# A change to a kernel

A Trainium2 kernel in raw Bass. Each change is traced through the code before it is run; then its result is given, and at the end why.

## The inputs

From the reference program:

~~~python
D_MODEL = 1024
BATCH = 1
SEQ = 256
DEPTH = 2
CHUNK = 64
Q_BLOCK = 128
ROPE_THETA = 500000.0
NORM_EPS = 1e-6
NEG_INF = -1e30
N_EVEN = (DEPTH + 1) // 2
N_ODD = DEPTH // 2
H_A = 8
Q_LORA = 256
KV_LORA = 128
NOPE_A = 64
ROPE_A = 32
V_A = 64
H_B = 8
DH_B = 64
ROT_B = DH_B // 4
H_IDX = 8
D_IDX = 32
ROT_IDX = D_IDX // 4
TOPK_MAX = 256
EVEN_SPLIT_SIZES = (Q_LORA, KV_LORA, ROPE_A, H_B * DH_B, H_B * DH_B, H_B * DH_B, H_IDX * D_IDX, D_IDX, H_IDX)
IN_EVEN = sum(EVEN_SPLIT_SIZES)
MIX_EVEN = H_A * V_A + H_B * DH_B
H_C = 8
DH_C = 64
ROT_C = DH_C // 4
IN_ODD = 3 * H_C * 2 * DH_C
MIX_ODD = H_C * 2 * DH_C
D_FF = 2816
N_EXP = 8
TOP_E = 2
D_FF_E = 3584
kernel_name = 'hybrid_mla_dsa_diffattn_moe_streaming'
_drawn_inputs = setup_inputs
def setup_inputs(seed: int = 0) -> dict:
    key = jax.random.key(seed)
    keys = jax.random.split(key, 32)
    kl = [keys[i] for i in range(32)]
    f32 = jnp.float32
    def w(i, shape, fan_in):
        return jax.random.normal(kl[i], shape, f32) * fan_in ** -0.5
    def gain(i, shape):
        return 1.0 + 0.02 * jax.random.normal(kl[i], shape, f32)
    E, O = N_EVEN, N_ODD
    return {
        'x': jax.random.normal(kl[0], (BATCH, SEQ, D_MODEL), f32),
        'ev_norm_mix': gain(1, (E, D_MODEL)),
        'ev_w_in': w(2, (E, D_MODEL, IN_EVEN), D_MODEL),
        'ev_g_q_lat': gain(3, (E, Q_LORA)),
        'ev_w_uq': w(4, (E, Q_LORA, H_A * (NOPE_A + ROPE_A)), Q_LORA),
        'ev_g_kv_lat': gain(5, (E, KV_LORA)),
        'ev_w_ukv': w(6, (E, KV_LORA, H_A * (NOPE_A + V_A)), KV_LORA),
        'ev_g_idx_k': gain(7, (E, D_IDX)),
        'ev_w_out': w(8, (E, MIX_EVEN, D_MODEL), MIX_EVEN),
        'ev_norm_ffn': gain(9, (E, D_MODEL)),
        'ev_w_gate': w(10, (E, D_MODEL, D_FF), D_MODEL),
        'ev_w_up': w(11, (E, D_MODEL, D_FF), D_MODEL),
        'ev_w_down': w(12, (E, D_FF, D_MODEL), D_FF),
        'od_norm_mix': gain(13, (O, D_MODEL)),
        'od_w_qkv': w(14, (O, D_MODEL, IN_ODD), D_MODEL),
        'od_lambda_q1': 0.1 * jax.random.normal(kl[15], (O, DH_C), f32),
        'od_lambda_k1': 0.1 * jax.random.normal(kl[16], (O, DH_C), f32),
        'od_lambda_q2': 0.1 * jax.random.normal(kl[17], (O, DH_C), f32),
        'od_lambda_k2': 0.1 * jax.random.normal(kl[18], (O, DH_C), f32),
        'od_g_sub': gain(19, (O, 2 * DH_C)),
        'od_w_out': w(20, (O, MIX_ODD, D_MODEL), MIX_ODD),
        'od_norm_ffn': gain(21, (O, D_MODEL)),
        'od_w_router': w(22, (O, D_MODEL, N_EXP), D_MODEL),
        'od_w_gate_e': w(23, (O, N_EXP, D_MODEL, D_FF_E), D_MODEL),
        'od_w_up_e': w(24, (O, N_EXP, D_MODEL, D_FF_E), D_MODEL),
        'od_w_down_e': w(25, (O, N_EXP, D_FF_E, D_MODEL), D_FF_E),
        'final_norm': gain(26, (D_MODEL,)),
    }
def setup_inputs(seed=0):
    import zlib
    import numpy as np
    out = dict(_drawn_inputs(seed))
    spreads = {}
    factors = {'ev_g_q_lat': 3.838,
     'od_norm_mix': 2.691,
     'final_norm': 22.131,
     'od_lambda_k1': 3.233,
     'od_lambda_k2': 5.143,
     'od_g_sub': 3.308,
     'od_norm_ffn': 3.071}
    for name, (base, spread) in spreads.items():
        noise = np.random.default_rng([zlib.crc32(name.encode()), seed]).standard_normal(out[name].shape)
        drawn = base * np.exp(spread * noise) if base else spread * noise
        out[name] = __import__('jax').numpy.asarray(drawn.astype(out[name].dtype))
    for name, factor in factors.items():
        out[name] = (out[name] * factor).astype(out[name].dtype)
    return out
~~~

## The kernel

This version passes the check below. Parts that the changes do not touch are left out, as marked.

~~~python
import math
from contextlib import ExitStack
import concourse.bass as bass
from concourse import mybir
ALU = mybir.AluOpType
ACT = mybir.ActivationFunctionType
AX = mybir.AxisListType
F32 = mybir.dt.float32
F32R = mybir.dt.float32r
I32 = mybir.dt.int32
U32 = mybir.dt.uint32
P = 128
S, D = 256, 1024
T = S // P
KC = D // P
# ... lines 16 to 19 left out
H = 8
NOPE, ROPE_A, V_A = 64, 32, 64
DH = 64
Q_LORA, KV_LORA = 256, 128
D_IDX = 32
D_FF, D_FF_E, N_EXP = 2816, 3584, 8
IN_EVEN = 2248
C_Q, C_KV, K_ROPE, Q_B, K_B, V_B, Q_I, K_I, W_I = 0, 256, 384, 416, 928, 1440, 1952, 2208, 2240
# ... lines 28 to 32 left out
RAW, HL = 7, 3
TW = 2048
T_UQ, T_UKV, T_OUT0 = 4, 6, 12
IN_TILES = [(0, 1), (2, 3), (5, 7), (8, 9), (10, 11)]
T_FFN = 16
FFN_STEPS = 6
T_QKV = T_FFN + 33
T_OUT1 = T_QKV + 12
# ... lines 41 to 48 left out
LAST = N_EXP - 1
# ... lines 50 to 53 left out
COEF, RECIP_1, HEAD_MS, LAM, NEG_LAM, LAST_MS = 16, 32, 64, 80, 84, 88
G_MIX0, G_QL, G_KV, G_FFN0, G_MIX1, G_SUB, G_FFN1, N_GAINS = 0, 8, 10, 11, 19, 27, 28, 36
K_ID, K_IOTA, K_TRI, K_HID, K_E, N_CONST = 0, 128, 256, 384, 768, 776
# ... lines 57 to 75 left out
def trunk(nc, a):
    x_in, consts_in, rope_in, out = a["x"], a["consts"], a["rope"], a["out"]
    with ExitStack() as ctx:
        base = 16512
        limit = 229368
        def at(name, offset, shape, dt=F32):
            return nc.alloc_sbuf_tensor_at(name, shape, dt, offset=offset).ap()
# ... lines 83 to 91 left out
        def sem(name):
            return ctx.enter_context(nc.semaphore(name))
        raw, _ = sb("raw", [P, RAW, TW])
        w_hi, _ = sb("w_hi", [P, HL, TW], F32R)
        w_lo, _ = sb("w_lo", [P, HL, TW], F32R)
        x, _ = sb("x_sb", [P, T, D])
        xt_hi, xt_at = sb("xt_hi", [P, KC, S], F32R)
        xt_lo, _ = sb("xt_lo", [P, KC, S], F32R)
        z, z_at = sb("z", [P, T, ZW])
        qa, qa_at = sb("qa", [P, T, H, NOPE + ROPE_A])
        ka, ka_at = sb("ka", [P, T, H, NOPE + ROPE_A])
        qk_t, qk_at = sb("qk_t", [P, 2, KC, S])
        idx_t, idx_at = sb("idx_t", [P, 3, S])
        sc, sc_at = sb("sc", [P, 3, 512])
        pr, pr_at = sb("pr", [P, 3, 512])
        pt, _ = sb("pt", [P, 2, 2, P])
        cst, _ = sb("cst", [P, N_CONST])
        rope, _ = sb("rope_sb", [P, T, N_ROT])
        key_mask, _ = sb("key_mask", [P, T, S])
        gains, _ = sb("gains", [P, N_GAINS])
        stat, _ = sb("stat", [P, 96])
        sums, _ = sb("sums", [P, 64])
        peak, _ = sb("peak", [P, 4, 2])
        recip, _ = sb("recip", [P, 8])
        top8, _ = sb("top8", [P, 8])
# ... lines 117 to 129 stand in the diff
        oc_hi = at("oc_hi", qa_at, [P, 4, S], F32R)
        oc_lo = at("oc_lo", qa_at + 4096, [P, 4, S], F32R)
# ... lines 132 to 147 left out
        ident_r = at("ident_r", qa_at + 10240, [P, P], F32R)
# ... lines 149 to 162 left out
        ident = cst[:, K_ID:K_ID + P]
# ... lines 164 to 166 left out
        ones, _ = sb("ones", [P, P])
        ones_r, _ = sb("ones_r", [P, P], F32R)
        tri_r, _ = sb("tri_r", [P, P], F32R)
        iota_1, _ = sb("iota_1", [P, P])
        chose_r, _ = sb("chose_r", [P, T, 8], F32R)
        hidden = [cst[:, K_HID:K_HID + P], cst[:, K_HID + P:K_HID + P + S]]
        B = [nc.alloc_psum_tensor(f"bank{i}", [P, 512], F32).ap() for i in range(8)]
# ... lines 174 to 177 left out
        raw_landed = [sem(f"raw_landed{i}") for i in range(RAW)]
        hi_ready = sem("hi_ready")
        lo_ready = sem("lo_ready")
        tile_used = sem("tile_used")
# ... lines 182 to 195 left out
        o_t = sem("o_t")
        o_filled_hi = sem("o_filled_hi")
# ... lines 198 to 207 stand in the diff
        unit_out = [sem(f"unit_out{q}") for q in range(19)]
        v_step = sem("v_step")
# ... lines 210 to 214 left out
        ix_dots = sem("ix_dots")
        ix_relu = sem("ix_relu")
        ix_sum = sem("ix_sum")
# ... lines 218 to 220 left out
        mixed = sem("mixed")
# ... lines 222 to 224 left out
        o_out = sem("o_out")
# ... lines 226 to 235 left out
        wr_split = sem("wr_split")
# ... lines 237 to 312 left out
        PRE = pre_tiles()
        size_of = [c * w for c, w, _ in PRE]
        def turn_idx(g):
            return (idx_t[:, 0:2, :].rearrange("p c t -> p (c t)"), P, 512) if g == 0 else (idx_t[:, 2, :], P, S)
# ... lines 317 to 323 stand in the diff
        block = ctx.enter_context(nc.Block())
        @block.sync
        def _(sp):
            sp.dma_start(x[:, :, :], x_in[0].rearrange("(b p) d -> p b d", p=P)).then_inc(x_landed, 16)
            for i, (chunks, width, src) in enumerate(PRE):
                if i >= RAW:
                    sp.wait_ge(lo_ready, i - RAW + 1)
                sp.dma_start(slot(raw, i % RAW, chunks, width), src).then_inc(raw_landed[i % RAW], 16)
# ... lines 332 to 368 left out
        def _(act):
            act.dma_start(cst[:, :], consts_in).then_inc(cst_landed, 16)
            act.dma_start(gain_rows[G_MIX0:G_MIX0 + 8, :], a["ev_norm_mix"][0].rearrange("(c p) -> c p", p=P)).then_inc(mix_landed, 16)
            def hi_part(i, size=None):
                size = size_of[i] if size is None else size
                act.wait_ge(raw_landed[i % RAW], 16 * (i // RAW + 1))
# ... lines 375 to 380 stand in the diff
                act.wait_ge(tile_used, j * JOB + g - HL + 1)
                act.activation(w_hi[:, g % HL, :], raw[:, g % RAW, :], ACT.Copy).then_inc(hi_ready, 1)
# ... lines 383 to 390 left out
            def root(c0, n):
                counts["var"] += 1
                act.wait_ge(var_ready, counts["var"])
                act.activation(stat[:, c0:c0 + n], stat[:, c0:c0 + n], ACT.Sqrt).then_inc(root_ready, 1)
# ... lines 395 to 413 left out
            def in_unit(q):
                c0, c1 = IN_COLS[q]
                act.wait_ge(tile_used, IN_TILES[q][1] + 1)
                act.activation(z[:, 0, c0:c1], B[2 * (q % 2)][:, 0:c1 - c0], ACT.Copy, scale=stat[:, 0:1]).then_inc(unit_out[q], 1)
# ... lines 418 to 424 left out
            def fill_o(layer, half, b):
                dst = (xt_hi, ob_hi, oc_hi, ob_hi)[2 * layer + half]
                act.wait_ge(o_t, 4 * layer + 2 * half + b + 1)
                act.activation(dst[:, 0:4, b * P:b * P + P], B[o_bank(half, b)].rearrange("p (c t) -> p c t", c=4), ACT.Copy,
                               scale=gains[:, G_SUB:G_SUB + 1] if layer else 1.0).then_inc(o_filled_hi, 1)
# ... lines 430 to 468 left out
            for q in range(2):
                src = B[4 + 2 * q].rearrange("p (h d) -> p h d", h=4)
# ... lines 471 to 475 left out
            def turn(first, n, dst):
                for g in range(n):
                    if (first + g) % 2 == 0:
                        act.wait_ge(turn_t, first + g + 1)
                        d, parts, width = dst(g)
                        act.activation(d, B[turn_bank(first + g)][0:parts, 0:width], ACT.Copy).then_inc(turn_s, 1)
            turn(0, 2, turn_idx)
            hi_part(9)
# ... lines 484 to 497 stand in the diff
                        nk = P * (i // H % 2 + 1)
# ... lines 499 to 501 left out
                        act.activation(pr[:, i % 3, 0:nk], sc[:, i % 3, 0:nk], ACT.Exp, bias=peak[:, i % 3, 0:1], scale=-1.0,
                                       accum_out=sums[:, i:i + 1]).then_inc(exps, 1)
                    if i >= 2:
                        v = i - 2
                        nk = P * (v // H % 2 + 1)
# ... lines 507 to 509 left out
                        act.activation(pt[:, v % 2].rearrange("p k q -> p (k q)")[:, 0:nk], B[6][:, 0:nk], ACT.Copy)\
# ... lines 511 to 536 stand in the diff
                    u = 4 * H + n
                    if i < H:
                        nk = P * (i // 4 + 1)
# ... lines 540 to 546 left out
                    if i >= 2:
                        v = u - 2
                        nk = P * ((i - 2) // 4 + 1)
                        act.wait_ge(probs_t, v + 1)
                        act.wait_ge(pv, v - 1)
# ... lines 552 to 566 stand in the diff
            fill_o(0, 1, 0)
            hi_part(T_FFN)
# ... lines 569 to 574 left out
            act.activation(ones_r, ones, ACT.Copy).then_inc(wr_split, 1)
# ... lines 576 to 621 left out
            turn(16, 2, lambda g: turn_c(0, 1, g))
            hi_part(T_QKV + 7)
# ... lines 624 to 667 stand in the diff
            fill_block(0, lambda c: G_FFN1 + c)
# ... lines 669 to 756 left out
        def _(pool):
# ... lines 758 to 793 left out
            def rotate_unit(k):
                c0 = QKV_COLS[k]
                pool.wait_ge(unit_out[11 + k], 2)
# ... lines 797 to 813 stand in the diff
                .then_inc(late_landed, 16)
            pool.dma_start(gain_row, a["od_norm_ffn"].to_broadcast([P, D])).then_inc(gain_row_landed, 16)
# ... lines 816 to 828 left out
        def _(dve):
            steps = [0]
            def link(ins):
                steps[0] += 1
                ins.then_inc(v_step, 1)
                dve.wait_ge(v_step, steps[0])
            def lo_part(i):
                size = size_of[i]
# ... lines 837 to 842 stand in the diff
                dve.tensor_tensor(w_lo[:, g % HL, :], raw[:, g % RAW, :], w_hi[:, g % HL, :].bitcast(F32), ALU.subtract)\
                   .then_inc(lo_ready, 1)
            counts = {"squares": 0, "root": 0, "chunks": 0, "inverse": 0}
            def inverse_root(c0, n, squared, scale=1.0):
                counts["squares"] += squared
                dve.wait_ge(squares, counts["squares"])
                dve.tensor_scalar(stat[:, c0:c0 + n], stat[:, c0:c0 + n], scale, EPS, ALU.mult, ALU.add).then_inc(var_ready, 1)
                counts["root"] += 1
                dve.wait_ge(root_ready, counts["root"])
# ... lines 852 to 868 left out
            def in_unit(q):
                c0, c1 = IN_COLS[q]
                dve.wait_ge(tile_used, IN_TILES[q][1] + 1)
                dve.tensor_scalar(z[:, 1, c0:c1], B[2 * (q % 2) + 1][:, 0:c1 - c0], stat[:, 1:2], None, ALU.mult)\
                   .then_inc(unit_out[q], 1)
# ... lines 874 to 881 left out
            def fill_o(layer, half, b):
                hi, dst = ((xt_hi, xt_lo), (ob_hi, ob_lo), (oc_hi, oc_lo), (ob_hi, ob_lo))[2 * layer + half]
                hi, dst = hi[:, 0:4, b * P:b * P + P].bitcast(F32), dst[:, 0:4, b * P:b * P + P]
                src = B[o_bank(half, b)].rearrange("p (c t) -> p c t", c=4)
                dve.wait_ge(o_filled_hi, 4 * layer + 2 * half + b + 1)
                if layer:
                    dve.scalar_tensor_tensor(dst, src, gains[:, G_SUB:G_SUB + 1], hi, ALU.mult, ALU.subtract).then_inc(o_filled_lo, 1)
                else:
                    dve.tensor_tensor(dst, src, hi, ALU.subtract).then_inc(o_filled_lo, 1)
# ... lines 891 to 912 left out
            def turn(first, n, dst):
                for g in range(n):
                    if (first + g) % 2:
                        dve.wait_ge(turn_t, first + g + 1)
                        d, parts, width = dst(g)
                        dve.tensor_copy(d, B[turn_bank(first + g)][0:parts, 0:width]).then_inc(turn_v, 1)
# ... lines 919 to 963 left out
            dve.wait_ge(tile_used, T_UKV + 1)
            for q in range(2):
                src = B[5 + 2 * q].rearrange("p (h d) -> p h d", h=4)
                dve.tensor_scalar(ka[:, 1, 4 * q:4 * q + 4, 0:NOPE], src[:, :, 0:NOPE], stat[:, 11:12], None, ALU.mult)\
                   .then_inc(unit_out[7 + q], 1)
                dve.tensor_scalar(z[:, 1, V_MLA + 256 * q:V_MLA + 256 * q + 256].rearrange("p (h d) -> p h d", h=4),
                                  src[:, :, NOPE:], stat[:, 11:12], None, ALU.mult).then_inc(unit_out[7 + q], 1)
            lo_part(8)
            turn(0, 2, turn_idx)
# ... lines 973 to 980 stand in the diff
                for s in range(2):
# ... lines 982 to 992 stand in the diff
                link(dve.max(top8[:, :], work))
                link(dve.match_replace(work, top8[:, :], work, TAKEN))
                if i % H == TOP_K // 8 - 1:
                    link(dve.tensor_scalar(work, work, TAKEN / 2, NEG, ALU.is_gt, ALU.mult))
            def leave_even(g):
                dst = o_a[:, g] if g < 2 else z[:, g - 2, Q_B:K_B]
                link(dve.reciprocal(recip[:, 0:8], sums[:, H * g:H * g + H]))
                dve.tensor_tensor(dst.rearrange("p (h d) -> p h d", h=H), B[7][:, :].rearrange("p (h d) -> p h d", h=H),
                                  recip[:, 0:8].unsqueeze(2).to_broadcast([P, H, DH]), ALU.mult).then_inc(o_out, 1)
            def attend_even(beside):
                for i in range(4 * H + 3):
                    if i < 4 * H:
                        b, nk = i // H % 2, P * (i // H % 2 + 1)
# ... lines 1006 to 1013 left out
                    if i >= 3 and (i - 3) % H == H - 1:
# ... lines 1015 to 1048 stand in the diff
            add_out(0, 0)
            fill_block(0, lambda c: G_FFN0 + c)
            add_out(0, 1)
# ... lines 1052 to 1055 left out
            def add_down(n, tiles):
                for half in range(2):
                    dve.wait_ge(tile_used, T_FFN + tiles[min(half, len(tiles) - 1)] + 1)
                    for b in range(T):
# ... lines 1060 to 1062 left out
                        part = x[:, b, 512 * half:512 * half + 512]
# ... lines 1064 to 1128 left out
            def attend_odd(half, beside):
                for i in range(H + 3):
                    n = H * half + i
                    u = 4 * H + n
                    if i < H:
                        b, nk = i // 4, P * (i // 4 + 1)
                        dve.wait_ge(scores, u + 1)
                        dve.wait_ge(exps, u - 2)
                        for c in range(2):
                            t = dve.tensor_tensor_reduce(sc[:, u % 3, c * S:c * S + nk], B[4 + c][:, 0:nk], hidden[b],
                                                         -DH ** -0.5, 3e38, ALU.add, ALU.min, peak[:, u % 3, c:c + 1])
# ... lines 1140 to 1160 stand in the diff
                dve.reciprocal(mean, mean).then_inc(inv_ready, 1)
                counts["inverse"] += 1
                dve.wait_ge(inv_ready, counts["inverse"])
                for g in range(g0, g0 + n):
                    o = z[:, g % 2, 512 * (g // 2):512 * (g // 2) + 512].rearrange("p (h d) -> p h d", h=4)
                    dve.scalar_tensor_tensor(o, o, 1.0 - LAMBDA_INIT,
                                             stat[:, HEAD_MS + 4 * g:HEAD_MS + 4 * g + 4].unsqueeze(2).to_broadcast([P, 4, 2 * DH]),
                                             ALU.mult, ALU.mult).then_inc(o_normed, 1)
# ... lines 1169 to 1185 stand in the diff
            lo_part(T_OUT1)
            dve.wait_ge(rows_cleared, 16 * (COLS + 1))
# ... lines 1188 to 1202 stand in the diff
            head_norm(3, 1)
            lo_part(T_OUT1 + 3)
            fill_o(1, 1, 1)
            dve.tensor_scalar(iota_1, iota, 1.0, None, ALU.add).then_inc(iota_ready, 1)
            dve.wait_ge(wr_split, 4)
            dve.tensor_tensor(wr_lo[:, :, :], wr[:, :, :], wr_hi[:, :, :].bitcast(F32), ALU.subtract).then_inc(wr_split_lo, 1)
# ... lines 1209 to 1399 left out
        def _(pe):
# ... lines 1401 to 1434 left out
            def in_half(q, half):
                tile, (c0, c1) = IN_TILES[q][half], IN_COLS[q]
                width = c1 - c0
                pe.wait_ge(hi_ready, tile + 1)
                for b in range(T):
                    for c in range(4):
                        kc = 4 * half + c
# ... lines 1442 to 1455 stand in the diff
                pe.wait_ge(o_filled_lo, 4 * layer + 2 * half + b + 1)
                pe.wait_ge(hi_ready, tile + 1)
# ... lines 1458 to 1464 stand in the diff
                if b == 1:
                    m.then_inc(tile_used, 1)
                elif half == 1:
                    m.then_inc(out_done, 1)
                yield
# ... lines 1470 to 1475 stand in the diff
                        pe.wait_ge(hi_ready, tile + k + 1)
                        for c in range(4):
# ... lines 1478 to 1481 left out
                        pe.wait_ge(lo_ready, tile + k + 1)
# ... lines 1483 to 1485 left out
                        if b == 1:
                            m.then_inc(tile_used, 1)
# ... lines 1488 to 1490 left out
            def qkv_half(k, half):
                tile = T_QKV + 2 * k + half
                pe.wait_ge(hi_ready, tile + 1)
                for b in range(T):
                    for c in range(4):
# ... lines 1496 to 1509 stand in the diff
            pe.wait_ge(gains_ready, 1)
            pe.wait_ge(x_landed, 16)
# ... lines 1512 to 1515 left out
            pe.transpose(B[7][:, 0:N_GAINS], gain_rows[:, :], ident[0:N_GAINS, 0:N_GAINS]).then_inc(gains_t, 1)
            all_of(in_half(1, 0))
            pe.wait_ge(unit_out[0], 2)
# ... lines 1519 to 1543 left out
            def turn(first, n, source, parts=P):
                for g in range(n):
                    G = first + g
                    if 4 <= G < 10:
                        pe.wait_ge(turn_v if G % 2 else turn_s, (G - 4) // 2 + 1)
                    elif G in (12, 13, 20, 21):
                        pe.wait_ge(turn_v if G % 2 else turn_s, (G - 2) // 2 + 1)
                    for k, ap in enumerate(source(g)):
                        m = pe.transpose(B[turn_bank(G)][0:parts, k * P:k * P + P], ap, ident)
                    m.then_inc(turn_t, 1)
            def heads_a(g):
                src = (qa, ka)[g // 4]
                return [src[:, b, h, :] for h in (2 * (g % 4), 2 * (g % 4) + 1) for b in range(T)]
# ... lines 1557 to 1562 stand in the diff
            pe.wait_ge(rot_ready, 1)
            for q in (7, 8):
# ... lines 1565 to 1592 stand in the diff
                        b, h, nk = i // H % 2, i % H, P * (i // H % 2 + 1)
# ... lines 1594 to 1625 left out
            def fill_o(layer, half, b):
                pe.wait_ge(o_normed if layer else o_out, 2 * half + b + 1)
                if layer:
                    o = z[:, b, 512 * half:512 * half + 512]
                else:
                    o = o_a[:, b, :] if half == 0 else z[:, b, Q_B:K_B]
                for c in range(4):
                    m = pe.transpose(B[o_bank(half, b)][:, c * P:c * P + P], o[:, c * P:c * P + P], ident)
                m.then_inc(o_t, 1)
            def out0_first():
                for b in range(T):
                    for q in range(2):
# ... lines 1638 to 1652 stand in the diff
                    fill_o(0, 0, 1)
# ... lines 1654 to 1660 stand in the diff
            all_of(out_half(0, 1, 0, 0))
            fill_o(0, 1, 1)
# ... lines 1663 to 1753 left out
            def attend_odd(half, beside):
                for i in range(H + 3):
# ... lines 1756 to 1771 left out
                    if i >= 3:
                        v, b, h = u - 3, (i - 3) // 4, 4 * half + (i - 3) % 4
                        pe.wait_ge(probs_out, v + 1)
                        if (i - 3) % 4 == 0:
                            pe.wait_ge(o_out, 4 + 2 * half + b)
                        for k in range(b + 1):
                            m = pe.matmul(B[7][:, 2 * DH * (h % 4):2 * DH * (h % 4) + 2 * DH], pt[:, v % 2, k, :],
                                          z[:, k, 2 * D + 2 * DH * h:2 * D + 2 * DH * h + 2 * DH], start=(k == 0), stop=(k == b))
# ... lines 1780 to 1809 stand in the diff
                for b in range(T):
                    for q in range(2):
                        yield from out_half(1, 0, b, q)
# ... lines 1813 to 1831 stand in the diff
            all_of(out_half(1, 1, 0, 1))
# ... lines 1833 to 1995 left out
~~~

## The check

Each version is built for the chip and then run in the instruction-level simulator with its race detector on. The run must end, and the outputs must be finite and agree with the reference within bounds. A version can fail by a data race, a semaphore race, a deadlock, NaN or inf, wrong values, a read of memory that it has not written, or a refusal by the build. The simulator fills memory that was never written with NaN and refuses most reads of bytes that still belong to an earlier tile.

## Change 1, to the kernel above

~~~diff
--- before.py
+++ after.py
@@ -117,13 +117,14 @@
         over, _ = sb("over", [P, 5], I32)
         rows, _ = sb("rows", [P, 4 * T], U32)
         slot_rows = nc.dram_tensor("slot_rows", [SLOTS, D], F32, kind="Internal").ap()
+        ix_b1 = [at("ix_b1_0", ka_at, [P, 512]), at("ix_b1_1", ka_at + 4096, [P, 512])]
         xn = at("xn", z_at + 16384, [P, T, D])
         sg = at("sg", z_at, [P, T, 512])
         hh = at("hh", z_at + 4096, [P, T, 512])
         lat_hi = at("lat_hi", qk_at, [P, 3, S], F32R)
         lat_lo = at("lat_lo", qk_at + 3072, [P, 3, S], F32R)
-        qb_t = at("qb_t", xt_at + 4096, [P, 4, S])
-        kb_t = at("kb_t", xt_at + 12288, [P, 4, S])
+        qb_t = [at("qb_t0", ka_at, [P, 2, S]), at("qb_t1", ka_at + 2048, [P, 2, S])]
+        kb_t = [at("kb_t0", ka_at + 4096, [P, 2, S]), at("kb_t1", idx_at, [P, 2, S])]
         ob_hi = at("ob_hi", qk_at, [P, 4, S], F32R)
         ob_lo = at("ob_lo", qk_at + 4096, [P, 4, S], F32R)
         rope_tmp = at("rope_tmp", ka_at + 2048, [P, 2, 2 * T * H * DH // 8])
@@ -198,10 +199,7 @@
         o_filled_lo = sem("o_filled_lo")
         out_done = sem("out_done")
         last_down = sem("last_down")
-        coef_ready = sem("coef_ready")
         o_normed = sem("o_normed")
-        weighed = sem("weighed")
-        o_squares = sem("o_squares")
         x_added = sem("x_added")
         p_step = sem("p_step")
         qk_roped = sem("qk_roped")
@@ -317,7 +315,7 @@
         def turn_a(g):
             return qk_t[0:NOPE + ROPE_A, g // 4, 2 * (g % 4):2 * (g % 4) + 2, :].rearrange("p c t -> p (c t)"), NOPE + ROPE_A, 512
         def turn_b(g):
-            return (qb_t, kb_t)[g // 2][:, 2 * (g % 2):2 * (g % 2) + 2, :].rearrange("p c t -> p (c t)"), P, 512
+            return (qb_t, kb_t)[g // 2][g % 2].rearrange("p c t -> p (c t)"), P, 512
         def turn_c(half, qk, pair):
             h = 4 * half + 2 * pair
             return qk_t[:, qk, h:h + 2, :].rearrange("p c t -> p (c t)"), P, 512
@@ -375,6 +373,23 @@
                 if i >= HL:
                     act.wait_ge(tile_used, i - HL + 1)
                 act.activation(w_hi[:, i % HL, 0:size], raw[:, i % RAW, 0:size], ACT.Copy).then_inc(hi_ready, 1)
+            def hi_piece(i, c):
+                n = size_of[i] // 4
+                if c == 0:
+                    act.wait_ge(raw_landed[i % RAW], 16 * (i // RAW + 1))
+                    act.wait_ge(tile_used, i - HL + 1)
+                part = act.activation(w_hi[:, i % HL, n * c:n * c + n], raw[:, i % RAW, n * c:n * c + n], ACT.Copy)
+                if c == 3:
+                    part.then_inc(hi_ready, 1)
+            def hi_pieces(i, plan):
+                for tile, first in plan:
+                    if first <= i < first + 4:
+                        hi_piece(tile, i - first)
+            def hi_halves(i, plan):
+                for tile, first in plan:
+                    if first <= i < first + 2:
+                        hi_piece(tile, 2 * (i - first))
+                        hi_piece(tile, 2 * (i - first) + 1)
             def job_hi(j, i):
                 g = T_MOE + i
                 act.wait_ge(raw_landed[g % RAW], j * (16 * JOB // RAW) + 16 * (g // RAW + 1))
@@ -484,14 +499,19 @@
             in_unit(2)
             turn(2, 8, turn_a)
             hi_part(10)
-            for k in range(8):
+            def dots_relu(k):
                 act.wait_ge(ix_dots, k + 1)
-                if k >= 3:
-                    act.wait_ge(ix_sum, 2 * (k - 2))
-                n = 2 * P * (k // 4 + 1)
-                act.activation(sc[:, k % 3, 0:n], B[4 + k % 4][:, 0:n], ACT.Relu, scale=(H * D_IDX) ** -0.5).then_inc(ix_relu, 1)
-                if k == 5:
-                    hi_part(11)
+                if k < 4:
+                    if k == 3:
+                        act.wait_ge(ix_sum, 2)
+                    dst, src = sc[:, k % 3, 0:2 * P], B[4 + k][:, 0:2 * P]
+                else:
+                    if k >= 6:
+                        act.wait_ge(ix_sum, 2 * (k - 1))
+                    dst, src = ix_b1[k % 2], B[k % 2]
+                act.activation(dst, src, ACT.Relu, scale=(H * D_IDX) ** -0.5).then_inc(ix_relu, 1)
+            for k in range(4):
+                dots_relu(k)
             def attend_even(beside):
                 for i in range(4 * H + 2):
                     if i < 4 * H:
@@ -511,26 +531,22 @@
                            .then_inc(probs_out, 1)
                     beside(i)
             def beside_even(i):
-                if i == 1:
+                if i < 4:
+                    dots_relu(4 + i)
+                elif i == 4:
                     in_unit(3)
-                elif i == 2:
-                    hi_part(T_OUT0)
-                elif i == 8:
-                    hi_part(T_OUT0 + 1)
+                elif i == 12:
+                    act.wait_ge(ix_sum, 2 * H)
+                    turn(10, 2, turn_b)
                 elif i == 13:
-                    in_unit(4)
-                elif i == 14:
-                    turn(10, 2, turn_b)
-                elif i == 15:
                     turn(12, 2, lambda g: turn_b(g + 2))
                 elif i == 16:
+                    in_unit(4)
+                elif i == 17:
                     fill_o(0, 0, 0)
-                elif i == 17:
-                    hi_part(T_OUT0 + 2)
                 elif i == 21:
                     fill_o(0, 0, 1)
-                elif i == 29:
-                    hi_part(T_OUT0 + 3)
+                hi_pieces(i, [(11, 5), (T_OUT0, 9), (T_OUT0 + 1, 13), (T_OUT0 + 2, 18), (T_OUT0 + 3, 28)])
             def attend_odd(half, beside):
                 for i in range(H + 2):
                     n = H * half + i
@@ -552,15 +568,6 @@
                         act.activation(pt[:, v % 2].rearrange("p k q -> p (k q)")[:, 0:nk], B[6][:, 0:nk], ACT.Copy)\
                            .then_inc(probs_out, 1)
                     beside(i)
-            def head_squares(g):
-                b, half = g % 2, g // 2
-                act.wait_ge(o_out, 4 + g + 1)
-                for h in range(4):
-                    o = z[:, b, 512 * half + 2 * DH * h:512 * half + 2 * DH * h + 2 * DH]
-                    if g or h:
-                        act.wait_ge(o_squares, 4 * g + h)
-                    act.activation(z[:, b, D:D + 2 * DH], o, ACT.Square, scale=(2 * DH) ** -0.5,
-                                   accum_out=stat[:, HEAD_MS + 4 * g + h:HEAD_MS + 4 * g + h + 1]).then_inc(o_squares, 1)
             act.wait_ge(lam_dots, 2)
             act.activation(stat[:, LAM:LAM + 2], stat[:, LAM:LAM + 2], ACT.Exp).then_inc(lam_exp, 1)
             attend_even(beside_even)
@@ -624,44 +631,30 @@
             def beside_first(i):
                 if i == 1:
                     qkv_unit(2)
-                elif i == 2:
-                    hi_part(T_QKV + 8)
-                elif i == 4:
-                    hi_part(T_QKV + 9)
                 elif i == 6:
                     qkv_unit(3)
-                    hi_part(T_QKV + 10)
-                elif i == 8:
-                    head_squares(0)
-                elif i == 9:
-                    hi_part(T_QKV + 11)
+                hi_halves(i, [(T_QKV + 8, 2), (T_QKV + 9, 4), (T_QKV + 10, 6), (T_QKV + 11, 8)])
             attend_odd(0, beside_first)
             qkv_unit(4)
             turn(18, 2, lambda g: turn_c(1, 0, g))
-            head_squares(1)
             root(HEAD_MS, 8)
             turn(20, 2, lambda g: turn_c(1, 1, g))
             hi_part(T_OUT1)
             def beside_second(i):
                 if i == 1:
                     qkv_unit(5)
-                    hi_part(T_OUT1 + 1)
                 elif i == 3:
                     fill_o(1, 0, 0)
-                elif i == 4:
-                    hi_part(T_OUT1 + 2)
                 elif i == 6:
                     fill_o(1, 0, 1)
-                elif i == 8:
-                    head_squares(2)
-                    root(HEAD_MS + 8, 4)
+                hi_halves(i, [(T_OUT1 + 1, 1), (T_OUT1 + 2, 4)])
             attend_odd(1, beside_second)
-            act.activation(ident_r, ident, ACT.Copy).then_inc(wr_split, 1)
+            root(HEAD_MS + 8, 4)
             fill_o(1, 1, 0)
-            head_squares(3)
             root(HEAD_MS + 12, 4)
             hi_part(T_OUT1 + 3)
             fill_o(1, 1, 1)
+            act.activation(ident_r, ident, ACT.Copy).then_inc(wr_split, 1)
             act.wait_ge(late_landed, 32)
             act.activation(wr_hi[:, :, :], wr[:, :, :], ACT.Copy).then_inc(wr_split, 1)
             job_hi(0, 0)
@@ -797,17 +790,8 @@
                 rotate(z[:, :, c0:c0 + 512].rearrange("p b (n d) -> p b n d", n=H), H)
             rotate_unit(0)
             rotate_unit(1)
-            for n in range(2 * H):
-                u, nk = 4 * H + n, P * (n // 4 % 2 + 1)
-                pool.wait_ge(coef_ready, n + 1)
-                p_0, p_1 = pr[:, u % 3, 0:nk], pr[:, u % 3, S:S + nk]
-                pool.tensor_scalar(p_1, p_1, stat[:, COEF + n:COEF + n + 1], None, ALU.mult).then_inc(weighed, 1)
-                pool.wait_ge(weighed, n + 1)
-                pool.tensor_tensor(p_0, p_0, p_1, ALU.add).then_inc(mixed, 1)
-                if n == 6:
-                    rotate_unit(3)
-                elif n == 7:
-                    rotate_unit(4)
+            rotate_unit(3)
+            rotate_unit(4)
             pool.wait_ge(o_out, 8)
             pool.dma_start(wr[:, :, :], a["od_w_router"][0].rearrange("(c p) e -> p c e", p=P)).then_inc(late_landed, 16)
             pool.dma_start(final_gain[:, :], a["final_norm"].rearrange("(o d) -> o d", o=1).to_broadcast([P, D]))\
@@ -837,6 +821,23 @@
                 dve.wait_ge(hi_ready, i + 1)
                 dve.tensor_tensor(w_lo[:, i % HL, 0:size], raw[:, i % RAW, 0:size], w_hi[:, i % HL, 0:size].bitcast(F32),
                                   ALU.subtract).then_inc(lo_ready, 1)
+            def lo_piece(i, c):
+                n = size_of[i] // 4
+                if c == 0:
+                    dve.wait_ge(hi_ready, i + 1)
+                part = dve.tensor_tensor(w_lo[:, i % HL, n * c:n * c + n], raw[:, i % RAW, n * c:n * c + n],
+                                         w_hi[:, i % HL, n * c:n * c + n].bitcast(F32), ALU.subtract)
+                if c == 3:
+                    part.then_inc(lo_ready, 1)
+            def lo_pieces(i, plan):
+                for tile, first in plan:
+                    if first <= i < first + 4:
+                        lo_piece(tile, i - first)
+            def lo_halves(i, plan):
+                for tile, first in plan:
+                    if first <= i < first + 2:
+                        lo_piece(tile, 2 * (i - first))
+                        lo_piece(tile, 2 * (i - first) + 1)
             def job_lo(j, i):
                 g = T_MOE + i
                 dve.wait_ge(hi_ready, j * JOB + g + 1)
@@ -973,8 +974,7 @@
             lo_part(9)
             in_unit(2)
             turn(2, 8, turn_a)
-            lo_part(10)
-            for k in range(8):
+            def index_sum(k):
                 b, r = k // 4, k % 4
                 nk = P * (b + 1)
                 dve.wait_ge(ix_relu, k + 1)
@@ -982,11 +982,12 @@
                     h = r + 4 * s
                     if r or s:
                         dve.wait_ge(ix_sum, 2 * k + s)
-                    dve.scalar_tensor_tensor(key_mask[:, b, 0:nk], sc[:, k % 3, s * nk:s * nk + nk], z[:, b, W_I + h:W_I + h + 1],
+                    src = ix_b1[k % 2][:, s * nk:s * nk + nk] if b else sc[:, k % 3, s * nk:s * nk + nk]
+                    dve.scalar_tensor_tensor(key_mask[:, b, 0:nk], src, z[:, b, W_I + h:W_I + h + 1],
                                              key_mask[:, b, 0:nk] if r or s else hidden[b], ALU.mult, ALU.add).then_inc(ix_sum, 1)
-                if k == 6:
-                    lo_part(11)
-            dve.wait_ge(ix_sum, 2 * H)
+            for k in range(4):
+                index_sum(k)
+            dve.wait_ge(ix_sum, H)
             def top_k(i):
                 b, nk = i // H, P * (i // H + 1)
                 work = key_mask[:, b, 0:nk]
@@ -1015,34 +1016,30 @@
                         dve.wait_ge(pv, i - 2)
                         leave_even((i - 3) // H)
             def beside_even(i):
-                if i < 4 * H and i % (2 * H) < H:
-                    top_k(i if i < H else i - H)
-                if i == 0:
+                if i < 4:
+                    index_sum(4 + i)
+                elif i == 4:
                     in_unit(3)
-                elif i == 3:
-                    lo_part(T_OUT0)
-                elif i == 9:
-                    lo_part(T_OUT0 + 1)
-                elif i == 10:
+                elif i == 12:
+                    dve.wait_ge(ix_sum, 2 * H)
+                    turn(10, 2, turn_b)
+                elif i == 13:
+                    turn(12, 2, lambda g: turn_b(g + 2))
+                elif i == 16:
+                    in_unit(4)
+                elif i == 18:
+                    fill_o(0, 0, 0)
+                elif i == 22:
+                    fill_o(0, 0, 1)
+                elif i == 28:
                     dve.wait_ge(lam_exp, 1)
                     link(dve.tensor_tensor(stat[:, LAM + 2:LAM + 3], stat[:, LAM + 1:LAM + 2], stat[:, LAM:LAM + 1], ALU.subtract))
                     link(dve.tensor_scalar(stat[:, NEG_LAM:NEG_LAM + 1], stat[:, LAM + 2:LAM + 3], -LAMBDA_INIT, None, ALU.add))
-                elif i == 13:
-                    in_unit(4)
-                elif i == 14:
-                    turn(10, 2, turn_b)
-                elif i == 15:
-                    turn(12, 2, lambda g: turn_b(g + 2))
-                elif i == 17:
-                    fill_o(0, 0, 0)
-                elif i == 18:
-                    lo_part(T_OUT0 + 2)
-                elif i == 22:
-                    fill_o(0, 0, 1)
-                elif i == 30:
-                    lo_part(T_OUT0 + 3)
                 elif i == 34:
                     fill_o(0, 1, 0)
+                if 4 <= i < 20:
+                    top_k(i - 4)
+                lo_pieces(i, [(10, 4), (11, 9), (T_OUT0, 13), (T_OUT0 + 1, 19), (T_OUT0 + 2, 24), (T_OUT0 + 3, 30)])
             attend_even(beside_even)
             lo_part(T_FFN)
             fill_o(0, 1, 1)
@@ -1140,21 +1137,31 @@
                         t.then_inc(masked, 1)
                     if 1 <= i <= H:
                         m = n - 1
-                        k = 4 * H + 2 * m
+                        k, v = 4 * H + 2 * m, u - 1
+                        nk = P * ((i - 1) // 4 + 1)
                         dve.wait_ge(exps, u)
                         link(dve.reciprocal(stat[:, RECIP_1 + m:RECIP_1 + m + 1], sums[:, k + 1:k + 2]))
-                        dve.scalar_tensor_tensor(stat[:, COEF + m:COEF + m + 1], sums[:, k:k + 1], stat[:, RECIP_1 + m:RECIP_1 + m + 1],
-                                                 stat[:, NEG_LAM:NEG_LAM + 1], ALU.mult, ALU.mult).then_inc(coef_ready, 1)
+                        link(dve.scalar_tensor_tensor(stat[:, COEF + m:COEF + m + 1], sums[:, k:k + 1],
+                                                      stat[:, RECIP_1 + m:RECIP_1 + m + 1], stat[:, NEG_LAM:NEG_LAM + 1],
+                                                      ALU.mult, ALU.mult))
+                        dve.scalar_tensor_tensor(pr[:, v % 3, 0:nk], pr[:, v % 3, S:S + nk], stat[:, COEF + m:COEF + m + 1],
+                                                 pr[:, v % 3, 0:nk], ALU.mult, ALU.add).then_inc(mixed, 1)
                     beside(i)
                     if i in (6, 10):
                         g = 2 * half + (i - 6) // 4
                         dve.wait_ge(pv, u - 2)
-                        dve.tensor_copy(z[:, g % 2, 512 * half:512 * half + 512], B[7][:, :]).then_inc(o_out, 1)
+                        o = z[:, g % 2, 512 * half:512 * half + 512]
+                        dve.tensor_copy(o, B[7][:, :]).then_inc(o_out, 1)
+                        dve.wait_ge(o_out, 4 + g + 1)
+                        for h in range(4):
+                            part = o[:, 2 * DH * h:2 * DH * h + 2 * DH]
+                            one = dve.tensor_tensor_reduce(z[:, g % 2, D + 2 * DH * h:D + 2 * DH * h + 2 * DH], part, part, 1.0 / (2 * DH), 0.0,
+                                                           ALU.mult, ALU.add, stat[:, HEAD_MS + 4 * g + h:HEAD_MS + 4 * g + h + 1])
+                        link(one)
             def head_norm(g0, n):
                 sum_0 = sums[:, 4 * H + 8 * g0:4 * H + 8 * (g0 + n)].rearrange("p (h c) -> p h c", c=2)[:, :, 0]
                 mean = stat[:, HEAD_MS + 4 * g0:HEAD_MS + 4 * (g0 + n)]
                 link(dve.scalar_tensor_tensor(recip[:, 0:4 * n], sum_0, EPS, sum_0, ALU.mult, ALU.mult))
-                dve.wait_ge(o_squares, 4 * (g0 + n))
                 dve.tensor_tensor(mean, mean, recip[:, 0:4 * n], ALU.add).then_inc(var_ready, 1)
                 counts["root"] += 1
                 dve.wait_ge(root_ready, counts["root"])
@@ -1169,17 +1176,11 @@
             def beside_first(i):
                 if i == 1:
                     qkv_unit(2)
-                elif i == 3:
-                    lo_part(T_QKV + 8)
-                elif i == 5:
-                    lo_part(T_QKV + 9)
                 elif i == 6:
                     qkv_unit(3)
-                elif i == 7:
-                    lo_part(T_QKV + 10)
+                lo_halves(i, [(T_QKV + 8, 3), (T_QKV + 9, 5), (T_QKV + 10, 7), (T_QKV + 11, 9)])
             attend_odd(0, beside_first)
             qkv_unit(4)
-            lo_part(T_QKV + 11)
             turn(18, 2, lambda g: turn_c(1, 0, g))
             head_norm(0, 2)
             turn(20, 2, lambda g: turn_c(1, 1, g))
@@ -1188,15 +1189,12 @@
             def beside_second(i):
                 if i == 1:
                     qkv_unit(5)
-                elif i == 2:
-                    lo_part(T_OUT1 + 1)
                 elif i == 4:
                     fill_o(1, 0, 0)
-                elif i == 5:
-                    lo_part(T_OUT1 + 2)
                 elif i == 7:
                     fill_o(1, 0, 1)
-                elif i == 9:
+                lo_halves(i, [(T_OUT1 + 1, 2), (T_OUT1 + 2, 5)])
+                if i == 9:
                     head_norm(2, 1)
             attend_odd(1, beside_second)
             fill_o(1, 1, 0)
@@ -1442,14 +1440,16 @@
                         chunk_filled(kc, q == 0 and b == 0)
                         with_hi(B[2 * (q % 2) + b][:, 0:width], xt_hi[:, kc, b * P:b * P + P], xt_lo[:, kc, b * P:b * P + P],
                                 hi_of(tile, c, width), kc == 0)
-                    yield
+                        if c % 2:
+                            yield
                 pe.wait_ge(lo_ready, tile + 1)
                 for b in range(T):
                     for c in range(4):
                         kc = 4 * half + c
                         m = with_lo(B[2 * (q % 2) + b][:, 0:width], xt_hi[:, kc, b * P:b * P + P], lo_of(tile, c, width), kc == KC - 1)
-                m.then_inc(tile_used, 1)
-                yield
+                    if b == 1:
+                        m.then_inc(tile_used, 1)
+                    yield
             def out_half(layer, half, b, q):
                 tile = (T_OUT0, T_OUT1)[layer] + 2 * half + q
                 o_hi, o_lo = ((xt_hi, xt_lo), (ob_hi, ob_lo), (oc_hi, oc_lo), (ob_hi, ob_lo))[2 * layer + half]
@@ -1458,7 +1458,8 @@
                 for c in range(4):
                     with_hi(B[2 * q + b][:, :], o_hi[:, c, b * P:b * P + P], o_lo[:, c, b * P:b * P + P], hi_of(tile, c, 512),
                             half == 0 and c == 0)
-                yield
+                    if c % 2:
+                        yield
                 pe.wait_ge(lo_ready, tile + 1)
                 for c in range(4):
                     m = with_lo(B[2 * q + b][:, :], o_hi[:, c, b * P:b * P + P], lo_of(tile, c, 512), half == 1 and c == 3)
@@ -1470,6 +1471,9 @@
             def all_of(pieces):
                 for _ in pieces:
                     pass
+            def some_of(pieces, n):
+                for _ in range(n):
+                    next(pieces)
             def first_unit(tile, base, added, n_added):
                 for b in range(T):
                     for k in range(2):
@@ -1496,14 +1500,16 @@
                         kc = 4 * half + c
                         with_hi(B[2 * (k % 2) + b][:, :], xt_hi[:, kc, b * P:b * P + P], xt_lo[:, kc, b * P:b * P + P],
                                 hi_of(tile, c, 512), kc == 0)
-                    yield
+                        if c % 2:
+                            yield
                 pe.wait_ge(lo_ready, tile + 1)
                 for b in range(T):
                     for c in range(4):
                         kc = 4 * half + c
                         m = with_lo(B[2 * (k % 2) + b][:, :], xt_hi[:, kc, b * P:b * P + P], lo_of(tile, c, 512), kc == KC - 1)
-                m.then_inc(tile_used, 1)
-                yield
+                    if b == 1:
+                        m.then_inc(tile_used, 1)
+                    yield
             pe.wait_ge(cst_landed, 16)
             pe.wait_ge(mix_landed, 16)
             pe.transpose(B[7][:, 0:8], gain_rows[0:8, :], ident[0:8, 0:8]).then_inc(gains_t, 1)
@@ -1557,6 +1563,8 @@
             def dense():
                 for q in (3, 4):
                     pe.wait_ge(unit_out[q - 2], 2)
+                    if q == 4:
+                        pe.wait_ge(ix_relu, 8)
                     for half in range(2):
                         yield from in_half(q, half)
             ahead = dense()
@@ -1565,28 +1573,26 @@
                 pe.wait_ge(unit_out[q], 4)
             turn(0, 2, lambda g: [z[:, b, Q_I + c * P:Q_I + c * P + P] for c in range(2) for b in range(T)] if g == 0
                  else [z[:, b, K_REP:K_REP + P] for b in range(T)])
-            next(ahead)
+            some_of(ahead, 2)
             pe.wait_ge(rot_ready, 2)
             turn(2, 4, heads_a, NOPE + ROPE_A)
-            next(ahead)
+            some_of(ahead, 2)
             turn(6, 4, lambda g: heads_a(g + 4), NOPE + ROPE_A)
-            next(ahead)
+            some_of(ahead, 2)
             pe.wait_ge(turn_s, 5)
             pe.wait_ge(turn_v, 5)
-            for b in range(T):
+            def index_dots(b, r, bank):
                 nk = P * (b + 1)
                 for s in range(2):
-                    for r in range(4):
-                        if s == 0 and b:
-                            pe.wait_ge(ix_relu, r + 1)
-                        m = pe.matmul(B[4 + r][:, s * nk:s * nk + nk], idx_t[32 * r:32 * r + 32, s, b * P:b * P + P],
-                                      idx_t[32 * r:32 * r + 32, 2, 0:nk], start=True, stop=True)
-                        if s:
-                            m.then_inc(ix_dots, 1)
-                next(ahead)
-            pe.wait_ge(ix_relu, 8)
+                    m = pe.matmul(B[bank][:, s * nk:s * nk + nk], idx_t[32 * r:32 * r + 32, s, b * P:b * P + P],
+                                  idx_t[32 * r:32 * r + 32, 2, 0:nk], start=True, stop=True)
+                m.then_inc(ix_dots, 1)
+            for r in range(4):
+                index_dots(0, r, 4 + r)
+            some_of(ahead, 2)
+            pe.wait_ge(ix_relu, 4)
             def head(qk, h):
-                return qk[DH * (h % 2):DH * (h % 2) + DH, h // 2, :]
+                return qk[h // 4][DH * (h % 2):DH * (h % 2) + DH, h // 2 % 2, :]
             def attend_even(beside):
                 for i in range(4 * H + 3):
                     if i < 4 * H:
@@ -1638,15 +1644,19 @@
                         yield from out_half(0, 0, b, q)
             ahead_out = out0_first()
             def beside_even(i):
-                if i in (0, 2, 4, 6, 8, 10, 12):
-                    next(ahead)
-                elif i == 13:
+                if i < 4:
+                    if i == 0:
+                        pe.wait_ge(unit_out[2], 2)
+                    elif i >= 2:
+                        pe.wait_ge(ix_relu, 3 + i)
+                    index_dots(1, i, i % 2)
+                elif i == 12:
                     pe.wait_ge(unit_out[3], 2)
                     pe.wait_ge(qk_roped, 1)
                     turn_qk(10)
-                elif i == 14:
+                elif i == 13:
                     turn_qk(12)
-                elif i == 15:
+                elif i == 17:
                     pe.wait_ge(unit_out[4], 2)
                     fill_o(0, 0, 0)
                 elif i == 20:
@@ -1654,7 +1664,9 @@
                 elif i == 33:
                     pe.wait_ge(masked, 4 * H)
                     fill_o(0, 1, 0)
-                if i in (18, 20, 22, 24, 26, 28, 30, 32):
+                if i < 16:
+                    next(ahead)
+                elif 19 <= i < 31:
                     next(ahead_out)
             attend_even(beside_even)
             all_of(ahead_out)
@@ -1780,30 +1792,26 @@
                         m.then_inc(pv, 1)
                     beside(i)
             ahead = dense()
-            next(ahead)
+            some_of(ahead, 2)
             pe.wait_ge(qk_roped, 2)
             turn_heads(14, 0, 0)
-            next(ahead)
-            next(ahead)
+            some_of(ahead, 4)
             pe.wait_ge(qk_roped, 3)
             turn_heads(16, 0, 1)
-            next(ahead)
+            some_of(ahead, 2)
             pe.wait_ge(turn_s, 9)
             pe.wait_ge(turn_v, 9)
             def beside_first(i):
-                for _ in range((1, 1, 2, 1, 2, 1, 2, 1, 2, 1, 0)[i]):
-                    next(ahead)
-                if i == 1:
+                if i == 2:
                     pe.wait_ge(unit_out[13], 2)
+                some_of(ahead, (2, 2, 3, 3, 3, 3, 3, 3, 3, 3, 0)[i])
             attend_odd(0, beside_first)
-            next(ahead)
             pe.wait_ge(qk_roped, 4)
             turn_heads(18, 1, 0)
-            next(ahead)
-            next(ahead)
+            some_of(ahead, 6)
             pe.wait_ge(qk_roped, 5)
             turn_heads(20, 1, 1)
-            next(ahead)
+            some_of(ahead, 2)
             pe.wait_ge(turn_s, 11)
             pe.wait_ge(turn_v, 11)
             def out1_first():
@@ -1813,19 +1821,17 @@
             ahead_out = out1_first()
             def beside_second(i):
                 if i < 2:
-                    next(ahead)
+                    some_of(ahead, 2)
                 elif i == 2:
                     pe.wait_ge(unit_out[15], 2)
                     fill_o(1, 0, 0)
                     pe.wait_ge(unit_out[16], 2)
                 elif i == 5:
-                    next(ahead_out)
                     fill_o(1, 0, 1)
-                elif i >= 6 and i < 9:
-                    next(ahead_out)
+                if i >= 4:
+                    some_of(ahead_out, (2, 1, 2, 1, 1, 1, 1)[i - 4])
             attend_odd(1, beside_second)
-            next(ahead_out)
-            next(ahead_out)
+            some_of(ahead_out, 2)
             fill_o(1, 1, 0)
             all_of(ahead_out)
             all_of(out_half(1, 1, 0, 0))
~~~

### Trace

1. The hunks, in order.
   - `ix_b1` is two 2048-byte views at `ka_at` and `ka_at + 4096`. `qb_t`/`kb_t` become pairs of 2048-byte views at `ka_at`, `+2048`, `+4096` and `idx_at`. Three semaphores go.
   - `turn_b` indexes these lists.
   - ACT gains `hi_piece`, `hi_pieces` and `hi_halves`. `dots_relu(4..7)` moves into attention on banks 0/1. `head_squares` goes, and `root(HEAD_MS + 8, 4)` and `ident_r` move later.
   - Pool loses the probability mix.
   - DVE gains `lo_piece`, takes over the mix and the head squares, and reschedules `top_k`.
   - PE generators yield more often. Index dots for block 1 go to `B[i % 2]`.

2. Overlays. `ka` holds 2·8·96·4 = 6144 bytes and `rope_tmp` covers `ka_at` 2048..4096. `ix_b1` covers 0..2048 and 4096..6144, so Pool's scratch is avoided. Could ACT write `ix_b1` before PE has transposed `ka`? `dots_relu(4)` waits `ix_dots >= 5`, set by matmuls behind turns 6 to 9 on PE, which the Trainium skill says completes matmuls in program order. Closed.

3. `qb_t0` and `kb_t0` overwrite `ix_b1`. ACT writes them at i = 12 and 13 after `act.wait_ge(ix_sum, 2 * H)`, so every DVE read is done. `qb_t1` overwrites `rope_tmp`; PE waits `qk_roped >= 1` before `turn_qk(10)` and DVE waits `turn_t`. `kb_t1` covers 2048 of the 3072 bytes of `idx_t`; DVE waits `turn_t >= 14`, behind all index dots. `turn_b(0..3)` gives q0, q1, k0, k1, and `head` reads `qk[h // 4]`, chunk `h // 2 % 2`; h = 5 gives list entry 1, chunk 0, as written.

4. Index ring. k = 4..7 use bank k % 2 on both sides. PE at i = 2 waits `ix_relu >= 5` and at i = 3 waits 6: the prior user of that bank is evacuated. ACT at k = 6 waits `ix_sum >= 10` and at k = 7 waits 12, exactly the sums of k = 4 and 5. Bank 0/1 entry waits `unit_out[2] >= 2`. Different row tiles writing one bank at once is a hazard by the Trainium skill's PSUM page; r = 0 and r = 2 share bank 0, but the `ix_relu` wait lies between. Block 0 keeps one bank per r.

5. `sc` reuse: DVE waits `ix_sum >= 8` before attention, and PE waits `ix_relu >= 4` before reusing banks 4 to 7. Closed.

6. Yield counts, even layer. `in_half` yields 4 + 2 = 6, so q = 3, 4 give 24. Consumed: 8 before attention, 16 for i < 16. Exact. q = 4 starts on step 13 at i = 4 and waits `ix_relu >= 8`, which ACT gives at its i = 3. Tile 9 ends at step 12 (i = 3) and `in_unit(3)` is at i = 4. Tile 11 ends at i = 15 and `in_unit(4)` is at i = 16.

7. Weight tiles. hi(11) at ACT i = 5..8 needs `tile_used` 9 (step 6); PE needs it at i = 10. lo(10) ends at DVE i = 7, needed at PE i = 8. lo(11) ends at 12, needed at 14. hi(12) 9..12, hi(13) 13..16 needs 11 (PE i = 9), hi(14) 18..21 needs 12 (i = 15). `out0_first` has 4·3 = 12 yields, used at 19..30; lo(13) ends at DVE 22, needed at PE 24. Tile 12 is released at PE 27, and hi(15) starts at ACT 28. hi(15) ends at 31 of 33; lo(15) ends at 33 of 34. No cycle.

8. `top_k`: block 0 runs at i = 4..11, block 1 at 12..19, needed from 16 and 24 by the old schedule's grouping. Block 1 follows the `ix_sum` 16 wait at i = 12.

9. Do turns 10 to 13 now collide with q = 4, live until i = 15? `turn_bank` is left out. A bank-related wait of PE there is `unit_out[3]`, which frees banks 2 and 3, while q = 4 is on banks 0 and 1. Nothing printed shows a clash. `fill_o(0, 0, 0)` at 17 waits `unit_out[4] >= 2`.

10. The DVE mix. At i, v = u − 1 and `exps >= u` covers head v. Both `stat` results are linked before use as scalars, meeting the Vector page's warning on same-engine reads. `(p_1 * COEF) + p_0` is what Pool computed, with `nk = P * ((i - 1) // 4 + 1)`. `mixed` still rises once per head.

11. Head squares. `o` is copied, then `dve.wait_ge(o_out, 4 + g + 1)`; g = 0 waits 5 after four even-layer increments. The scratch is `z[:, b, D:D+512]`, wider than before: head K columns 0..3. They were transposed by turn 17, whose `turn_t >= 18` DVE awaited. The reduce has scale 1/128, seed 0, mult then add: the mean square. `link(one)` waits for the last of four on an in-order queue, replacing `o_squares`.

12. Odd-layer counts. `dense` has 8 halves × 6 = 48 (k = 2 to 5, by the old 24 at three each). Consumed: 8 + 28 + 6 + 2 + 4 = 48. k = 2 ends at i = 1 and PE waits `unit_out[13]` at i = 2, before pv at 3. k = 3 ends at i = 5, unit at 6. hi(+8) at ACT 2 needs tile +5, used at i = 1; hi(+11) at 8 needs +8, used at i = 7. lo(+11) at DVE 9, 10 fits the 11 trips. `out1_first` has 12: 9 + 2, then `all_of`.

13. Moved root: DVE blocks in `head_norm(2, 1)` at i = 9 until ACT leaves `attend_odd(1)`. Does ACT need DVE past i = 9? ACT's last trip, i = 9, needs transposes of head 7, mixed by DVE at i = 8, and earlier `pv`. PE i = 9 needs no later DVE step; `o_out` 7 came at i = 6. ACT then reaches `root`. No deadlock. The later roots pair in order.

14. `ident_r` keeps its place before `wr_hi` in `wr_split`, so DVE's count of 4 still holds; PE's uses are left out. `rotate_unit(3)` and `(4)` still gate on `unit_out`.

15. No step leaves a fault. The riskiest access is ACT writing `qb_t0` over `ix_b1_0`, closed by `act.wait_ge(ix_sum, 2 * H)`. Residual doubt lies in hidden overlays and bank maps. The forecast is a pass.

Verdict before the run: it passes the check (chance of passing: 77 in 100).

### Result

The version deadlocked.

~~~text
DeadlockException: Deadlock detected!
simulate(): machine quiescent with 19 timeline(s) still parked — deadlock:
  Core 0: DVE waits for ACT, ACT waits for DVE.
  The program has branches, so an instruction said to be still to come may never run.
  Core 0: DVE is stuck at I-3129 (TensorTensor, kernel.py:828): hi_ready (Sem111) is 15 and must be >= 16. ACT I-1533 (Activation, kernel.py:381) would add 1, but comes 4 instructions after I-1528, where ACT is stuck; 133 more instructions would add to it.
  Core 0: ACT is stuck at I-1528 (EventSemaphore, just before kernel.py:522): masked (Sem166) is 31 and must be >= 32. DVE I-8792 (ISA, kernel.py:1010) would add 1, but comes 3 instructions after I-3129, where DVE is stuck; 16 more instructions would add to it.
  Core 0: PL is stuck at I-2677 (Memset, kernel.py:782): x_added (Sem134) is 0 and must be >= 1. DVE I-3147 (TensorTensor, kernel.py:899
~~~

## Trying a fix

DVE waits for `hi_ready` 16 (it is 15); ACT waits for `masked` 32 (it is 31). Tile `T_OUT0 + 3` is 15. `lo_pieces` starts it at DVE trip 30, and `lo_piece` with c = 0 waits for the whole tile, `i + 1` = 16. ACT cuts it at trips 28 to 31 and increments `hi_ready` only with piece 3, beside trip 31, after waiting for `masked` 32. DVE gives that count at the top of its trip 31, behind the blocked trip 30. The entry `(T_OUT0 + 3, 30)` set this off. A repair must start the low part at trip 31 or later. ACT cannot safely start earlier: PE releases tile 12 at trip 27. Trips end at 34, so two halves at 32 and 33 fit. The other printed plans start late enough.

~~~diff
--- before.py
+++ after.py
@@ -1040,5 +1040,6 @@
                 if 4 <= i < 20:
                     top_k(i - 4)
-                lo_pieces(i, [(10, 4), (11, 9), (T_OUT0, 13), (T_OUT0 + 1, 19), (T_OUT0 + 2, 24), (T_OUT0 + 3, 30)])
+                lo_pieces(i, [(10, 4), (11, 9), (T_OUT0, 13), (T_OUT0 + 1, 19), (T_OUT0 + 2, 24)])
+                lo_halves(i, [(T_OUT0 + 3, 32)])
             attend_even(beside_even)
             lo_part(T_FFN)
~~~

DVE now gives `masked` 32 at trip 31 before it waits for `hi_ready` 16, so ACT can finish piece 3. The halves issue pieces 0 to 3 at trips 32 and 33, and `lo_ready` keeps its order before `lo_part(T_FFN)`. PE takes tile 15 only after the attention loop. The odd-layer plans and step counts recount without a cycle. The remaining risk is an overlay, a bank map or the moved `ident_r` behind left-out lines, reached only now. Chance of passing: 80 in 100.

The patched version passed the check.

The run confirms that the wait cycle is gone and no second fault shows; the patched version was not run on a chip. The patch cures the fault: four pieces still run beside attention, from trip 32 in two trips. "A repair must start the low part at trip 31 or later" is false: `hi_halves` could make ACT signal at trip 29. "ACT cannot safely start earlier" guesses at left-out PE waits.

## Why change 1 failed

The rule comes from the code and the message: a wait must not precede, in its own stream, the work its signaller needs. Before the change `hi_part(T_OUT0 + 3)` converted and signalled the whole tile beside ACT's trip 29, and `lo_part(T_OUT0 + 3)` waited beside DVE's trip 30, so the signal needed nothing from DVE's later trips. The PSUM page of the Trainium skill calls the ScalarE and VectorE queues strict FIFO, and its hang page names unsatisfiable semaphore waits, so a chip would hang too (not run).

The trace in hindsight. Step 7 went wrong: "hi(15) ends at 31 of 33; lo(15) ends at 33 of 34. No cycle." It compared each tile's conversion with PE's use and with the end of the loop. It never compared the trip where DVE starts waiting, 30, with the trip where ACT signals, 31.

The other even-layer plans in that step do pass this comparison: ACT ends tile 11 at 8 and DVE starts at 9; tile 12, 12 and 13; tile 13, 16 and 19; tile 14, 21 and 24. Tile 15 is the exception, so step 15's "No step leaves a fault" is false as well.

The printed code showed it: `if c == 0: dve.wait_ge(hi_ready, i + 1)` against `if c == 3: part.then_inc(hi_ready, 1)`, with the two plan lists. ACT's `masked` wait is on a left-out line, so the trace could only infer it from the exponential's read of the `sc` scores; the message shows it, with ACT held at `masked` 32. Step 13 asked the right kind of question, whether ACT needs a later DVE trip, but only for the moved root.

In the odd layer several tiles have DVE waiting in the very trip where ACT signals, such as `(T_QKV + 8, 3)` against `(T_QKV + 8, 2)`. The patched version leaves these as they were and passed: there DVE increments `masked` and `mixed` before `beside(i)`, so ACT's same trip is not held up.

To carry over. When a conversion is split over loop trips on two engines, with the consumer waiting at its first piece and the producer signalling at its last, compare those two trips. The consumer's waiting trip must not come before the producer's signalling trip if that trip needs the consumer's same-numbered work. Where the two trips have the same number, the consumer must do that work before it waits.
